# A change to a kernel

A Trainium2 kernel in raw Bass. Each change is traced through the code before it is run; then its result is given, and at the end why.

## The inputs

From the reference program:

~~~python
D_MODEL = 2048
BATCH = 1
SEQ = 512
DEPTH = 1
HEAD_DIM = 64
D_RWKV = 1024
D_FOX = D_MODEL - D_RWKV
H_RWKV = D_RWKV // HEAD_DIM
H_FOX = D_FOX // HEAD_DIM
D_DECAY_LORA = 64
D_AAA_LORA = 64
D_GATE_LORA = 160
D_FF = 4 * D_MODEL
D_PLE = 256
Q_BLOCK = 128
NORM_EPS = 1e-6
GN_EPS = 64e-5
N_SHIFT = 3 * D_RWKV + D_DECAY_LORA + D_AAA_LORA + D_GATE_LORA
D_IN = N_SHIFT + 3 * D_FOX + H_FOX
RWKV_SPLITS = [D_RWKV, 2 * D_RWKV, 3 * D_RWKV, 3 * D_RWKV + D_DECAY_LORA, 3 * D_RWKV + D_DECAY_LORA + D_AAA_LORA]
FOX_SPLITS = [D_FOX, 2 * D_FOX, 3 * D_FOX]
kernel_name = "hybrid_rwkv7_fox_parallel_heads"
_drawn_inputs = setup_inputs
def setup_inputs(seed: int = 0) -> dict:
    key = jax.random.key(seed)
    ks = jax.random.split(key, 32)
    f32 = jnp.float32
    def nrm(k, shape, scale):
        return jax.random.normal(k, shape, f32) * scale
    L = DEPTH
    return {
        "x": nrm(ks[0], (BATCH, SEQ, D_MODEL), 1.0),
        "p": nrm(ks[1], (DEPTH, BATCH, SEQ, D_PLE), 1.0),
        "norm_mix": 1.0 + nrm(ks[2], (L, D_MODEL), 0.02),
        "w_in": nrm(ks[3], (L, D_MODEL, D_IN), D_MODEL ** -0.5),
        "mu_shift": 0.5 + nrm(ks[4], (L, N_SHIFT), 0.1),
        "w0": nrm(ks[5], (L, D_RWKV), 0.5),
        "w2": nrm(ks[6], (L, D_DECAY_LORA, D_RWKV), D_DECAY_LORA ** -0.5),
        "a0": nrm(ks[7], (L, D_RWKV), 0.1),
        "a2": nrm(ks[8], (L, D_AAA_LORA, D_RWKV), D_AAA_LORA ** -0.5),
        "g2": nrm(ks[9], (L, D_GATE_LORA, D_RWKV), D_GATE_LORA ** -0.5),
        "k_k": 0.85 + nrm(ks[10], (L, D_RWKV), 0.02),
        "k_a": 1.0 + nrm(ks[11], (L, D_RWKV), 0.02),
        "r_k": nrm(ks[12], (L, H_RWKV, HEAD_DIM), 0.1),
        "gn_w": 1.0 + nrm(ks[13], (L, D_RWKV), 0.02),
        "gn_b": nrm(ks[14], (L, D_RWKV), 0.02),
        "b_f": 3.0 + nrm(ks[15], (L, H_FOX), 1.0),
        "q_norm": 1.0 + nrm(ks[16], (L, HEAD_DIM), 0.02),
        "k_norm": 1.0 + nrm(ks[17], (L, HEAD_DIM), 0.02),
        "w_out": nrm(ks[18], (L, D_MODEL, D_MODEL), D_MODEL ** -0.5),
        "norm_mlp": 1.0 + nrm(ks[19], (L, D_MODEL), 0.02),
        "w_ff1": nrm(ks[20], (L, D_MODEL, D_FF), D_MODEL ** -0.5),
        "w_ff2": nrm(ks[21], (L, D_FF, D_MODEL), D_FF ** -0.5),
        "norm_ple": 1.0 + nrm(ks[22], (L, D_MODEL), 0.02),
        "w_ple_gate": nrm(ks[23], (L, D_MODEL, D_MODEL), D_MODEL ** -0.5),
        "w_ple_proj": nrm(ks[24], (L, D_PLE, D_MODEL), D_PLE ** -0.5),
        "norm_final": 1.0 + nrm(ks[25], (D_MODEL,), 0.02),
    }
def setup_inputs(seed=0):
    import zlib
    import numpy as np
    out = dict(_drawn_inputs(seed))
    spreads = {}
    factors = {'norm_mix': 3.358,
     'a0': 2.994,
     'k_k': 200.0,
     'k_a': 5.58,
     'gn_w': 58.112,
     'gn_b': 62.768,
     'q_norm': 32.492,
     'k_norm': 37.654,
     'norm_mlp': 11.604,
     'norm_ple': 200.0,
     'norm_final': 20.369,
     'p': 8.0,
     'w_ple_gate': 8.0,
     'w_ple_proj': 8.0}
    for name, (base, spread) in spreads.items():
        noise = np.random.default_rng([zlib.crc32(name.encode()), seed]).standard_normal(out[name].shape)
        drawn = base * np.exp(spread * noise) if base else spread * noise
        out[name] = __import__('jax').numpy.asarray(drawn.astype(out[name].dtype))
    for name, factor in factors.items():
        out[name] = (out[name] * factor).astype(out[name].dtype)
    return out
~~~

## The kernel

This version passes the check below. Parts that the changes do not touch are left out, as marked.

~~~python
import numpy as np
from contextlib import ExitStack
import concourse.bass as bass
from concourse import mybir
F32 = mybir.dt.float32
F32R = mybir.dt.float32r
ALU = mybir.AluOpType
ACT = mybir.ActivationFunctionType
AX = mybir.AxisListType
P = 128
D = 2048
T = 512
KT = D // P
HD = 64
DR = 1024
NPAIR = DR // P
FF = 4 * D
FG = FF // D
DPLE = 256
C = 64
NC = T // C
N_SHIFT = 3 * DR + 64 + 64 + 160
EPS = 1e-6
GN_EPS = 64e-5
UK = KT // 2
NEG = -1e30
Z_TILES = 50
Z_PAIR = 6
Z_COLUMNS = (DR, 0, 2 * DR, N_SHIFT, N_SHIFT + DR, N_SHIFT + 2 * DR)
C_ID, C_ONE, C_MASK, C_LVL = 0, 128, 256, 384
C_BLK, C_HEAD, C_HEADT, C_CAUS = 768, 896, 898, 1026
C_EYE2, C_RESET = 1154, 1218
C_SPREAD = C_RESET + T
C_COLS = C_SPREAD + 4 * P
# ... lines 35 to 56 left out
def build(nc, x, p, norm_mix, w_in, mu_shift, w0, w2, a0, a2, g2, k_k, k_a, r_k, gn_w, gn_b, b_f, q_norm,
# ... lines 58 to 60 left out
    def sg(name):
        if name not in sems:
            sems[name] = ctx.enter_context(nc.semaphore(name))
        return sems[name]
    def sb(name, shape, where, dt=F32):
        n = 4
        for s in shape[1:]:
            n *= s
        t = nc.alloc_sbuf_tensor_at(name, shape, dt, offset=where[0])
        where[0] += (n + 63) // 64 * 64
        return t
# ... lines 72 to 91 left out
    def const(c, n, parts=slice(0, P)):
        return cst[parts, c:c + n]
    ident, ones, eye2 = const(C_ID, P), const(C_ONE, P), const(C_EYE2, C)
    head_of = const(C_HEAD, 2)
    acc = [nc.alloc_psum_tensor(f"acc{i}", [P, T], F32) for i in range(2)]
    bank = [nc.alloc_psum_tensor(f"bank{i}", [P, T], F32) for i in range(6)]
    def dram(name, shape):
        return nc.dram_tensor(name, shape, F32, kind="Internal").ap()
    z_d = dram("z_d", (Z_TILES, P, T))
    zo_d = dram("zo_d", (48, T))
    h_d = dram("h_d", (KT, P, T))
    ab_d = dram("ab_d", (NC, P, NPAIR, 4, C))
    v_d = dram("v_d", (NC, P, NPAIR, C))
    bonus_d = dram("bonus_d", (NPAIR, P, T))
    fox_d = dram("fox_d", (NPAIR, P, T))
# ... lines 107 to 114 left out
    N_PAR = len(rows) + 4 + 2
    def pc(name, i=0):
        return par[:, bass.ds(col[name] + i, 1)]
    def flat(a):
        if len(a.shape) == 3:
            a = a.rearrange("a h d -> a (h d)")
        return a.rearrange("(a n) -> a n", a=1) if len(a.shape) == 1 else a
    def w_view(w):
        return w.rearrange("a (k p) n -> p (a k) n", p=P)
# ... lines 124 to 150 left out
    t2 = sb("t2", [P, T], at)
    ab = sb("ab", [P, NC, 4, C], at)
    bon = sb("bon", [P, T], at)
    cq = sb("cq", [P, T // P, 16], at)
# ... lines 155 to 212 left out
    N_CLEAR = len(diagonals)
    H = NPAIR // 2
    gbank = [bank[0:4], acc + bank[4:6]]
    pairs = [slice(g * H, (g + 1) * H) for g in range(2)]
    def flat2(t):
        return t.rearrange("p a t -> p (a t)")
    def m3(b, n=NPAIR):
        return b.rearrange("p (n t) -> p n t", n=n)
    def half(g, k, parts=slice(0, P)):
        return m3(gbank[g][k][parts, 0:H * C], H)
# ... lines 223 to 225 left out
    sgb = sb("sgb", [32, T], keep)
    ec = sb("ec", [P, NPAIR, NC], keep)
    assert side_end <= h_end - 3 * 2048 - 256 - 2048, side_end - h_end
    assert keep[0] <= h_end and at[0] <= h_end - 3 * 2048 - 256 - 2048, (at[0], h_end)
# ... lines 230 to 235 left out
    NB = 4
# ... lines 237 to 254 left out
    Z_ODD = 2
    M_OUT = Z_TILES
    M_FF = M_OUT + KT
    M_GATE = M_FF + FG * 2 * KT
    M_END = M_GATE + KT
    logit_banks = [bank[2][:, 0:P], bank[2][:, P:3 * P], bank[3][:, 0:3 * P], bank[4][:, :]]
    prob_banks = [bank[0][:, :], bank[5][:, P:], bank[2][:, 0:2 * P], bank[5][:, 0:P]]
    with nc.Block() as block:
        @block.sync
        def _(sp):
            def unit(slot, src, n):
                sp.wait_ge(sg("w_split"), n + 1)
                sp.dma_start(w_raw[:, slot, :, :], src).then_inc(sg(f"w_landed{slot}"), 16)
            def stream(view, row, column, m, tiles, outer=0):
                with sp.Fori(0, tiles // 2) as i:
                    for b in range(2):
                        for s in range(2):
                            unit(s, view[:, row + s * UK:row + (s + 1) * UK, bass.ds(i * (2 * P) + (column + b * P), P)],
                                 i * 4 + outer + Z_ODD + 2 * m + 2 * b + s)
# ... lines 274 to 294 left out
            def pair_units(i, m, t):
                for s in range(2):
                    unit(s, w_in_v[:, s * UK:(s + 1) * UK, bass.ds(i * P + (Z_COLUMNS[t] + (m - 2) // Z_PAIR * P), P)],
                         i * (2 * Z_PAIR) + (Z_ODD + 2 * m + s))
            def load_pair(i):
# ... lines 300 to 304 left out
                for t, dst in enumerate((kin, rin, vin, qin, k_in)):
                    dst = dst[:, 1:] if t < 3 else dst[:, :]
                    sp.dma_start(dst, z_d[bass.ds(i * Z_PAIR + (2 + t), 1), :, :].rearrange("a p t -> (a p) t")).then_inc(sg("side_landed"), 16)
                sp.dma_start(wa_in[0:64, :], w2[0, :, bass.ds(i * P, P)]).then_inc(sg("side_landed"), 16)
# ... lines 309 to 312 left out
            def load_fox_v(i):
                sp.wait_ge(sg("ev_free1"), i * 48 + 80)
                sp.dma_start(v_in[:, :], z_d[bass.ds(i * Z_PAIR + 7, 1), :, :].rearrange("a p t -> (a p) t")).then_inc(sg("fv_landed"), 16)
# ... lines 316 to 340 left out
            def load_chunk(b, n, j=0):
                chunk = bass.ds(j * 2 + n, 1)
                a, be, ka, v, ar = loads[b]
                for hf in range(2):
                    ph = slice(hf * HD, (hf + 1) * HD)
                    for dst, kind in ((a, 0), (be, 2), (ka, 3)):
                        sp.dma_start(dst[ph, :, hf, :], ab_d[chunk, ph, :, kind, :].rearrange("a p n t -> (a p) n t")).then_inc(sg(f"chunk_landed{b}"), 16)
                    sp.dma_start(v[ph, :, hf, :], v_d[chunk, ph, :, :].rearrange("a p n t -> (a p) n t")).then_inc(sg(f"chunk_landed{b}"), 16)
                sp.dma_start(ar[:, :, :, :], ab_d[chunk, :, :, 0:2, :].rearrange("a p n k t -> (a p) n k t")).then_inc(sg(f"chunk_landed{b}"), 16)
# ... lines 350 to 352 left out
            for k in range(4):
                sp.dma_start(yb[:, 2 * k:2 * k + 2, :], bonus_d[2 * k:2 * k + 2, :, :].rearrange("n p t -> p n t")).then_inc(sg("output_landed"), 16)
            sp.dma_start(g2a[:, :], g2[0, 0:P, :]).then_inc(sg("output_landed"), 16)
            sp.dma_start(g2b[:, :], g2[0, P:P + 32, :]).then_inc(sg("output_landed"), 16)
            with sp.Fori(0, NC // 2 - 1) as j:
                for b in range(2):
                    sp.wait_ge(sg("y_multiplied"), j * 4 + (2 * b + 4))
                    load_chunk(b, b + 2, j)
            sp.wait_ge(sg("y_taken"), 2 * NC + 2)
            sp.wait_ge(sg("state_ready"), 2 * NC + 2)
            sp.wait_ge(sg("state_bd_ready_a"), 2 * NC + 2)
            sp.wait_ge(sg("state_bd_ready_b"), 2 * NC + 2)
            sp.dma_start(spread4[:, :, :], consts[0:8, C_SPREAD:C_SPREAD + 4 * P].rearrange("p (s n) -> p s n", s=4)).then_inc(sg("output_landed"), 16)
            for k in range(4):
                sp.dma_start(yf[:, 2 * k:2 * k + 2, :], fox_d[2 * k:2 * k + 2, :, :].rearrange("n p t -> p n t")).then_inc(sg("output_landed"), 16)
            for k in range(4):
                if k == 2:
# ... lines 370 to 374 left out
            with sp.Fori(0, FG) as g:
                for view, m0, row, cc in ((ff1_v, 0, 0, D), (ff2_v, KT, KT, 0)):
                    with sp.Fori(0, KT // 2) as i:
                        for b in range(2):
                            for s in range(2):
                                r0 = s * UK
                                src = (view[:, r0:r0 + UK, bass.ds(g * D + i * (2 * P) + b * P, P)] if cc else
                                       view[:, bass.ds(g * KT + r0, UK), bass.ds(i * (2 * P) + b * P, P)])
                                unit(s, src, g * (4 * KT) + i * 4 + (Z_ODD + 2 * (M_FF + m0) + 2 * b + s))
            def gate_units(n, i=0):
                for s in range(2):
                    unit(s, gate_v[:, s * UK:(s + 1) * UK, bass.ds(i * (2 * P) + n * P, P)], i * 4 + (Z_ODD + 2 * (M_GATE + n) + s))
# ... lines 387 to 389 left out
            def ple_weights(b, c0, n):
                sp.wait_ge(sg("ple_split"), n + 1)
                sp.dma_start(pw[:, b, :, :], ple_v[:, :, bass.ds(c0, P)]).then_inc(sg(f"ple_landed{b}"), 16)
# ... lines 393 to 407 left out
        def _(pe):
# ... lines 409 to 414 left out
            def gemm(dst, hi, lo, n, width=P, ready=None, beside=None):
                for s in range(2):
                    pe.wait_ge(sg("w_split"), n + s + 3)
                    for k in range(UK):
                        kt = s * UK + k
                        if ready is not None and k == 0:
                            pe.wait_ge(sg("operand_split"), ready + (UK if s == 0 else KT))
                        wh, wl = w_hi[:, s, k, 0:width], w_lo[:, s, k, 0:width]
                        mm(dst, wh, hi[:, kt, :], start=kt == 0, stop=False)
# ... lines 424 to 429 left out
            def tiles(m, count, hi, lo, ready=None, outer=0, after=None):
                with pe.Fori(0, count // 2) as i:
                    for b in range(2):
                        pe.wait_ge(sg("acc_taken"), i * 2 + outer + (m + b + 1))
                        gemm(acc[b][:, :], hi, lo, i * 4 + outer * 2 + (Z_ODD + 2 * m + 2 * b), ready=ready)
                        if after:
                            after(i, b)
            def spread_sumsq(n):
                pe.wait_ge(sg("squares_summed"), 2 + KT * (n + 1))
                mm(bank[3][:, :], ones, sumsq[:, :], start=True, stop=True).then_inc(sg("sumsq_spread"), 1)
# ... lines 440 to 456 left out
            def pair_tiles(i, m, beside):
                for t in range(Z_PAIR):
                    pe.wait_ge(sg("acc_taken"), i * Z_PAIR + (m + t + 1))
                    gemm(acc[t % 2][:, :], a_hi, a_lo, i * (2 * Z_PAIR) + (Z_ODD + 2 * (m + t)), beside=lambda u: beside(i, 2 * t + u))
            def once(i, at):
                if at == 8:
                    pe.wait_ge(sg("f_cumulated"), 1)
                    for q in range(T // P):
                        last = mm(bank[0][:, q * 16:(q + 1) * 16], f1[:, q * P:(q + 1) * P], ident[0:16, 0:16], start=True, stop=True)
                    last.then_inc(sg("c_transposed"), 1)
            def logits(i, k):
                ph = slice(k * HD, (k + 1) * HD)
                for q, dst in enumerate(logit_banks):
                    mm(dst, qh[ph, q * P:(q + 1) * P], kh[ph, 0:(q + 1) * P], start=True, stop=True).then_inc(sg("logits_done"), 1)
            def transpose_probs(i, k):
                pe.wait_ge(sg("probs_ready"), i * 2 + (k + 1))
                for j, dst in enumerate(prob_banks):
                    for q in range(j, T // P):
                        last = nc.tensor.transpose(dst[:, (q - j) * P:(q - j + 1) * P], pr[:, q, j * P:(j + 1) * P], ident)
                last.then_inc(sg("probs_t_done"), 1)
            def weigh_values(i, k):
                ph = slice(k * HD, (k + 1) * HD)
                pe.wait_ge(sg("probs_t_taken"), i * 2 + (k + 1))
                for j in range(T // P):
                    last = mm(bank[1][ph, j * P:], vtm[:, j, ph], prt[:, j, j * P:], start=j == 0, stop=j == T // P - 1)
                last.then_inc(sg("heads_done"), 1)
            def side(i, at):
                if at == 2:
                    pe.wait_ge(sg("side_landed"), i * 144 + 144)
                    pe.wait_ge(sg("fox_taken"), i + 1)
                    mm(bank[0][:, :], wa_in[0:64, :], tx[0:64, :], start=True, stop=True)
                    mm(bank[1][:, :], wa_in[64:128, :], tx[64:128, :], start=True, stop=True).then_inc(sg("lora_multiplied"), 1)
                    pe.wait_ge(sg("k_squares_ready"), i + 1)
                    pe.wait_ge(sg("qk_squares_ready"), i * 2 + 2)
                    for q in range(T // P):
                        for n, src in enumerate((t1[:, :], sq[:, 0, :], sq[:, 1, :])):
                            last = mm(bank[5][:, 6 * q + 2 * n:6 * q + 2 * n + 2], src[:, q * P:(q + 1) * P], head_of, start=True, stop=True)
                    last.then_inc(sg("head_sums_done"), 1)
                if at == 3.5:
                    pe.wait_ge(sg("head_inverse_ready"), i + 1)
                    for q in range(T // P):
                        last = mm(bank[5][0:6, q * P:(q + 1) * P], hr[:, 6 * q:6 * q + 6], ident, start=True, stop=True)
                    last.then_inc(sg("head_rows_done"), 1)
                if at == 4.5:
                    pe.wait_ge(sg("head_rows_ready"), i + 1)
                    for n in range(3):
                        last = mm(bank[2 + n][:, :], spread[:, n, :], hrt[0:6, :], start=True, stop=True)
                    last.then_inc(sg("head_spread"), 1)
                if at == 5:
                    pe.wait_ge(sg("fv_landed"), i * 16 + 16)
                    for q in range(T // P):
                        last = nc.tensor.transpose(bank[0][:, q * P:(q + 1) * P], v_in[:, q * P:(q + 1) * P], ident)
                    last.then_inc(sg("fv_done"), 1)
                if at == 6:
                    pe.wait_ge(sg("qk_ready"), i * 3 + 3)
                    logits(i, 0)
                if at == 8:
                    pe.wait_ge(sg("rk_ready"), i + 1)
                    mm(bank[1][:, :], const(C_BLK, P), t2[:, :], start=True, stop=True).then_inc(sg("bonus_summed"), 1)
                    pe.wait_ge(sg("fv_ready"), i + 1)
                    transpose_probs(i, 0)
                if at == 9:
                    pe.wait_ge(sg("bonus_taken"), i + 1)
                    weigh_values(i, 0)
                    logits(i, 1)
                if at == 11:
                    transpose_probs(i, 1)
                if at == 12:
                    weigh_values(i, 1)
            pair_tiles(0, 2, once)
            with pe.Fori(0, NPAIR - 1) as i:
                pair_tiles(i, 2 + Z_PAIR, side)
            for at in (2, 3.5, 4.5, 5, 6, 8, 9, 11, 12):
                side(NPAIR - 1, at)
            pe.wait_ge(sg("diagonals_cleared"), N_CLEAR)
            pe.wait_ge(sg("fox_taken"), NPAIR + 1)
            def each(g, dst, lhs, rhs, sem):
                for n in range(H):
                    last = mm(m3(dst, H)[:, n, :], lhs(g * H + n), rhs(g * H + n), start=True, stop=True)
                last.then_inc(sg(sem), 1)
            def chunk(j, b):
                abd, bbd, kbd, vbd, ars = loads[b]
                def wait(name, g, n, k):
                    pe.wait_ge(sg(name), j * (4 * n) + (2 * (b * n + k) - 1 + g))
                pe.wait_ge(sg(f"chunk_landed{b}"), 144 * j + 144)
                for k, src in enumerate((bbd, kbd)):
                    for g in range(2):
                        each(g, gbank[g][k][:, :], lambda n: flat2(src[:, n, :, :]), lambda n: flat2(ars[:, n, :, :]), "products_done")
                for k, src, free in ((2, bbd, "state_ready"), (3, kbd, "y_taken"), (0, vbd, "products_ready")):
                    for g in range(2):
                        if k:
                            wait(free, g, 1, 1)
                        else:
                            wait(free, g, 2, 1)
                        for n in range(H):
                            last = nc.tensor.transpose(gbank[g][k][:, n * P:(n + 1) * P], flat2(src[:, g * H + n, :, :]), ident)
                        last.then_inc(sg("transposes_done"), 1)
                for g in range(2):
                    wait("products_ready", g, 2, 2)
                    wait("x_bd_ready", g, 6, 1)
                    each(g, gbank[g][1][:, 0:H * C], lambda n: flat2(xbd[:, n, :, :]), lambda n: eye2, "xt0_done")
                for lv in range(1, 6):
                    for g in range(2):
                        wait("n_ready", g, 5, lv)
                        wait("xt_ready", g, 5, lv)
                        each(g, gbank[g][1][:, 0:H * C], lambda n: flat2(nbd[:, lv % 2, n, :, :]), lambda n: xt[:, n, :], "pt_done")
                    for g in range(2):
                        if lv == 1:
                            wait("transposes_taken", g, 3, 1)
                        wait("pt_ready_a", g, 5, lv)
                        wait("pt_ready_b", g, 5, lv)
                        each(g, gbank[g][2][:, 0:H * C], lambda n: flat2(ptbd[:, n, :, :]), lambda n: xs[:, n, :], "dx_done")
                    if lv < 5:
                        for g in range(2):
                            if lv == 1:
                                wait("transposes_taken", g, 3, 2)
                            wait("x_bd_ready", g, 6, lv)
                            each(g, gbank[g][3][:, 0:H * C], lambda n: flat2(xbd[:, n, :, :]), lambda n: pt[:, n, :], "dxt_done")
                for g in range(2):
                    wait("m_ready", g, 1, 1)
                    wait("v_stacked", g, 1, 1)
                    wait("state_ready", g, 1, 1)
                    for n in range(g * H, (g + 1) * H):
                        o = half(g, 0)[:, n % H, :]
                        mm(o, flat2(abd[:, n, :, :]), st[:, n, :], start=True, stop=False)
                        last = mm(o, flat2(mbd[:, n, :, :]), vst[:, n, :], start=False, stop=True)
                    last.then_inc(sg("r_done"), 1)
                for g in range(2):
                    wait("r_ready", g, 1, 1)
                    wait("x_bd_ready", g, 6, 6)
                    each(g, gbank[g][1][:, 0:H * C], lambda n: flat2(xbd[:, n, :, :]), lambda n: rr[:, n, :], "sa_done")
                for g in range(2):
                    wait("sa_ready_a", g, 1, 1)
                    wait("sa_ready_b", g, 1, 1)
                    for n in range(g * H, (g + 1) * H):
                        o = half(g, 2)[:, n % H, :]
                        mm(o, bt[:, n, :], sa[:, n, :], start=True, stop=False)
                        last = mm(o, ktm[:, n, :], vst[:, n, :], start=False, stop=True)
                    last.then_inc(sg("s_done"), 1)
                for g in range(2):
                    wait("state_bd_ready_a", g, 1, 1)
                    wait("state_bd_ready_b", g, 1, 1)
                    for n in range(g * H, (g + 1) * H):
                        o = half(g, 3)[:, n % H, :]
                        mm(o, flat2(stbd[:, n, :, :]), ars[:, n, 1, :], start=True, stop=False)
                        mm(o, flat2(sabd[:, n, :, :]), gb[:, n, 1, :], start=False, stop=False)
                        last = mm(o, vt[:, n, :], gk[:, n, 1, :], start=False, stop=True)
                    last.then_inc(sg("y_multiplied"), 1)
            with pe.Fori(0, NC // 2) as j:
                for b in range(2):
                    chunk(j, b)
            pe.wait_ge(sg("output_landed"), 16 * 11)
            pe.wait_ge(sg("y_taken"), 2 * NC + 2)
            for i in range(NPAIR // NB):
                for n in range(NB):
                    if i:
                        pe.wait_ge(sg("y_scaled"), NB * (i - 1) + n + 1)
                    mm(bank[n][:, :], const(C_BLK, P), y_all[:, NB * i + n, :], start=True, stop=True).then_inc(sg("mean_done"), 1)
                def gate(n):
                    if i:
                        pe.wait_ge(sg("y_finished"), NB * (i - 1) + n + 1)
                    f = slice((NB * i + n) * P, (NB * i + n + 1) * P)
                    mm(gate_banks[n][:, :], g2a[:, f], sga[:, :], start=True, stop=False)
                    mm(gate_banks[n][:, :], g2b[:, f], sgb[:, :], start=False, stop=True).then_inc(sg("gates_done"), 1)
                for n in range(NB - 1):
                    gate(n)
                if i:
                    pe.wait_ge(sg("y_finished"), NB * i)
                for n in range(NB):
                    pe.wait_ge(sg("y_squares_ready"), NB * i + n + 1)
                    for q in range(T // P):
                        last = mm(bank[5][:, 8 * q + 2 * n:8 * q + 2 * n + 2], squares[n][:, q * P:(q + 1) * P], head_of, start=True, stop=True)
                last.then_inc(sg("head_sums_done"), 1)
                pe.wait_ge(sg("head_inverse_ready"), NPAIR + i + 1)
                for q in range(T // P):
                    last = mm(bank[5][0:8, q * P:(q + 1) * P], hr[:, 8 * q:8 * q + 8], ident, start=True, stop=True)
                last.then_inc(sg("head_rows_done"), 1)
                pe.wait_ge(sg("head_rows_ready"), NPAIR + i + 1)
                for n in range(NB):
                    mm(bank[n][:, :], spread4[:, n, :], hrt[:, :], start=True, stop=True).then_inc(sg("head_spread"), 1)
                gate(NB - 1)
            pe.wait_ge(sg("operand_split"), 2 * KT)
            tiles(M_OUT, KT, a_hi, a_lo)
            spread_sumsq(1)
            with pe.Fori(0, FG) as g:
                tiles(M_FF, KT, b_hi, b_lo, ready=2 * KT, outer=g * (2 * KT))
                tiles(M_FF + KT, KT, a_hi, a_lo, ready=g * KT + 3 * KT, outer=g * (2 * KT))
            spread_sumsq(2)
            pe.wait_ge(sg("p_landed"), 16)
            for k in range(2):
                for q in range(T // P):
                    last = nc.tensor.transpose(bank[k][:, q * P:(q + 1) * P], p_in[:, q, k * P:(k + 1) * P], ident)
            last.then_inc(sg("p_transposed"), 1)
            pe.wait_ge(sg("p_split"), 1)
            def embed(i, b):
                pe.wait_ge(sg("ple_split"), 2 * i + b + 3)
                pe.wait_ge(sg("ple_taken"), 2 * i + b + 1)
                for k in range(2):
                    mm(bank[b][:, :], pw_hi[:, b, k, :], p_hi[:, k, :], start=k == 0, stop=False)
                    mm(bank[b][:, :], pw_hi[:, b, k, :], p_lo[:, k, :], start=False, stop=False)
                    last = mm(bank[b][:, :], pw_lo[:, b, k, :], p_hi[:, k, :], start=False, stop=k == 1)
                last.then_inc(sg("ple_done"), 1)
            tiles(M_GATE, KT, b_hi, b_lo, ready=(3 + FG) * KT, after=embed)
            spread_sumsq(3)
            with pe.Fori(0, KT // 2) as i:
                for b in range(2):
                    pe.wait_ge(sg("final_ready"), 2 * i + b + 1)
                    pe.wait_ge(sg("out_ready"), 2 * i + b + 1)
                    for q in range(T // P):
                        last = nc.tensor.transpose(bank[4 + b][:, q * P:(q + 1) * P], hn[:, b, q * P:(q + 1) * P], ident)
                    last.then_inc(sg("final_transposed"), 1)
        @block.scalar
        def _(act):
            act.sem_inc(sg("xt_taken"), 2)
            act.sem_inc(sg("y_taken"), 2)
            act.sem_inc(sg("state_bd_ready_a"), 2)
            act.sem_inc(sg("fox_taken"), 1)
            act.sem_inc(sg("fox_stored"), 16)
            act.sem_inc(sg("features_stored"), 48)
            act.sem_inc(sg("out_ready"), 2)
            A = nc.scalar.activation
            def settled():
                act.sem_inc(sg("act_waits_taken"), 1)
            def hi_unit(s, i, m, outer=0, a_turn=2):
                act.wait_ge(sg(f"w_landed{s}"), i * (16 * a_turn) + outer * 16 + 16 * (m + 3))
                act.wait_ge(sg("unit_done"), i * (2 * a_turn) + outer * 2 + (Z_ODD + 2 * m + s + 1))
                A(w_hi[:, s, :, :], w_raw[:, s, :, :], ACT.Copy).then_inc(sg("w_hi_ready"), 1)
            def next_units(i, m, outer=0):
                for s in range(2):
                    hi_unit(s, i, m + 1, outer)
            def fold(hi, gain, f, n, b, gains=True):
                act.wait_ge(sg("h_ready"), n + 1)
                if gains:
                    A(hi[:, bass.ds(f, 1), :], h[:, bass.ds(f, 1), :], ACT.Copy, scale=pc(gain, f)).then_inc(sg("operand_hi_ready"), 1)
                act.wait_ge(sg("squares_summed"), n + 1)
                settled()
                A(sq[:, b:b + 1, :], h[:, bass.ds(f, 1), :], ACT.Square).then_inc(sg("squares_ready"), 1)
            def root(n):
                act.wait_ge(sg("mean_square_ready"), n + 1)
                A(tmp[:, :], tmp[:, :], ACT.Sqrt).then_inc(sg("rms_ready"), 1)
            act.wait_ge(sg("parameters_transposed"), 1)
            A(par[:, :], bank[0][:, 0:160], ACT.Copy).then_inc(sg("parameters_ready"), 1)
            act.wait_ge(sg("parameters_ready"), 1)
            with act.Fori(0, KT // 2) as i:
                for b in range(2):
                    act.wait_ge(sg("x_transposed"), 2 * i + b + 3)
                    settled()
                    A(h[:, bass.ds(2 * i + b, 1), :], bank[1 + b][:, :].rearrange("p (a t) -> p a t", a=1), ACT.Copy).then_inc(sg("h_ready"), 1)
                    act.wait_ge(sg("h_ready"), 2 * i + b + 1)
                    act.sem_inc(sg("xt_taken"), 1)
                    fold(a_hi, "norm_mix", 2 * i + b, 2 * i + b, b)
            for s in range(2):
                act.wait_ge(sg(f"w_landed{s}"), 32)
                act.wait_ge(sg("unit_done"), s + 1)
                A(w_hi[:, s, :, 0:48], w_raw[:, s, :, 0:48], ACT.Copy).then_inc(sg("w_hi_ready"), 1)
            next_units(0, -1)
            root(0)
            def stage(m, count, outer=0, body=None, peel=False):
                with act.Fori(0, count // 2) as i:
                    for b in range(2):
                        next_units(i, m + b, outer)
                        if body:
                            body(i, b)
            stage(0, 2)
            def pair_tiles(i, m, beside):
                for t in range(Z_PAIR):
                    for s in range(2):
                        hi_unit(s, i, m + t + 1, a_turn=Z_PAIR)
                        beside(i, 2 * t + s + 1)
            def once(i, at):
                if at == 5:
                    act.wait_ge(sg("lora_shifted"), 1)
                    A(tx[0:64, :], t1[0:64, :], ACT.Tanh)
                    A(tx[64:128, :], t1[64:128, :], ACT.Copy)
                    act.wait_ge(sg("lora_shifted"), 2)
                    A(sga[:, :], t2[:, :], ACT.Sigmoid)
                    act.wait_ge(sg("lora_shifted"), 3)
                    A(sgb[:, :], ks[0:32, :], ACT.Sigmoid).then_inc(sg("lora_features_ready"), 1)
                if at == 6:
                    act.wait_ge(sg("f_prepared"), 1)
                    A(f2[:, :], f2[:, :], ACT.Exp, scale=-1.0).then_inc(sg("f_exp"), 1)
                    act.wait_ge(sg("f_exp"), 1)
                    A(f2[:, :], f2[:, :], ACT.Ln, bias=cst[0:16, C_ONE:C_ONE + 1]).then_inc(sg("f_log"), 1)
                if at == 8:
                    act.wait_ge(sg("c_ready"), 1)
                    act.dma_start(c_d, f3[:, :]).then_inc(sg("c_stored"), 16)
                    act.wait_ge(sg("c_transposed"), 1)
                    A(cq[:, :, :], bank[0][:, 0:64].rearrange("p (q n) -> p q n", q=4), ACT.Copy).then_inc(sg("cq_ready"), 1)
            def exps(i, k):
                for q in range(T // P):
                    act.wait_ge(sg("logits_max_ready"), i * 8 + (4 * k + q + 1))
                    w = pr[:, q, 0:(q + 1) * P]
                    A(w, w, ACT.Exp, bias=nmx[:, q:q + 1], accum_out=rsum[:, q:q + 1]).then_inc(sg("exp_ready"), 1)
            def normalize(i, k):
                act.wait_ge(sg("sums_inverted"), i * 2 + (k + 1))
                for q in range(T // P):
                    w = pr[:, q, 0:(q + 1) * P]
                    last = A(w, w, ACT.Copy, scale=rinv[:, q:q + 1])
                last.then_inc(sg("probs_ready"), 1)
            def take_probs(i, k):
                act.wait_ge(sg("probs_t_done"), i * 2 + (k + 1))
                if k:
                    act.wait_ge(sg("heads_done"), i * 2 + 1)
                for j, src in enumerate(prob_banks):
                    last = A(prt[:, j, j * P:], src, ACT.Copy)
                last.then_inc(sg("probs_t_taken"), 1)
            def side(i, at):
                if at == 1:
                    act.wait_ge(sg("side_landed"), i * 144 + 144)
# ... lines 766 to 781 left out
                if at == 4:
                    act.wait_ge(sg("exps_ready"), i * 3 + 1)
                    settled()
                    A(ec[:, bass.ds(i, 1), :], e_in[:, :].rearrange("p (a c t) -> p a c t", a=1, c=NC)[:, :, :, C - 1], ACT.Copy).then_inc(sg("ends_ready"), 1)
                if at == 5:
                    act.wait_ge(sg("fv_done"), i + 1)
# ... lines 788 to 794 left out
                if at == 9:
                    act.wait_ge(sg("features_made"), i + 1)
                    act.dma_start(ab_d[:, :, bass.ds(i, 1), :, :].rearrange("c p a k t -> p c (a k t)"), ab[:, :, :, :].rearrange("p c k t -> p c (k t)")).then_inc(sg("features_stored"), 16)
                    act.dma_start(v_d[:, :, bass.ds(i, 1), :].rearrange("c p a t -> p c (a t)"), vs[:, :].rearrange("p (c t) -> p c t", c=NC)).then_inc(sg("features_stored"), 16)
                    act.dma_start(bonus_d[bass.ds(i, 1), :, :].rearrange("a p t -> (a p) t"), bon[:, :]).then_inc(sg("features_stored"), 16)
                    exps(i, 1)
# ... lines 801 to 815 left out
            def chunk(j, b):
                def wait(name, g, n, k):
                    act.wait_ge(sg(name), j * (4 * n) + (2 * (b * n + k) - 1 + g))
                lo = slice(0, HD)
                def transposed(k):
                    dst = (bt, ktm, vt)[k]
                    for g in range(2):
                        wait("transposes_done", g, 3, k + 1)
                        A(dst[:, pairs[g], :], m3(gbank[g][(2, 3, 0)[k]][:, :], H), ACT.Copy).then_inc(sg("transposes_taken"), 1)
                def x_on_diagonal(g):
                    A(xbd[0:HD, pairs[g], 0, :], xs[0:HD, pairs[g], :], ACT.Copy)
                    A(xbd[HD:P, pairs[g], 1, :], xs[HD:P, pairs[g], :], ACT.Copy).then_inc(sg("x_bd_ready"), 1)
                for g in range(2):
                    wait("x_ready", g, 6, 1)
                    x_on_diagonal(g)
                transposed(0)
                for lv in range(1, 6):
                    for g in range(2):
                        wait("pt_done", g, 5, lv)
                        A(ptbd[lo, pairs[g], 0, :], half(g, 1, lo), ACT.Copy)
                        A(pt[lo, pairs[g], :], half(g, 1, lo), ACT.Copy).then_inc(sg("pt_ready_a"), 1)
                    if lv < 3:
                        transposed(lv)
                    for g in range(2):
                        wait("x_ready", g, 6, lv + 1)
                        if lv < 5:
                            wait("dxt_done", g, 4, lv)
                        x_on_diagonal(g)
                for g in range(2):
                    wait("sa_done", g, 1, 1)
                    wait("y_multiplied", g, 1, 1)
                    A(sabd[lo, pairs[g], 0, :], half(g, 1, lo), ACT.Copy)
                    A(sa[lo, pairs[g], :], half(g, 1, lo), ACT.Copy).then_inc(sg("sa_ready_a"), 1)
                for g in range(2):
                    wait("y_multiplied", g, 1, 2)
                    settled()
                    A(y_all[:, pairs[g], bass.ds(j * (2 * C) + b * C, C)], half(g, 3), ACT.Copy).then_inc(sg("y_taken"), 1)
                    wait("state_ready", g, 1, 2)
                    A(stbd[lo, pairs[g], 0, :], st[lo, pairs[g], :], ACT.Copy).then_inc(sg("state_bd_ready_a"), 1)
            with act.Fori(0, NC // 2) as j:
                for b in range(2):
                    chunk(j, b)
            for i in range(NPAIR // NB):
# ... lines 859 to 865 left out
                if i == 0:
                    act.wait_ge(sg("output_landed"), 16 * 11)
                for n in range(NB):
                    A(a_hi[:, NPAIR + NB * i + n, :], yf[:, NB * i + n, :], ACT.Copy).then_inc(sg("operand_hi_ready"), 1)
# ... lines 870 to 877 left out
            def hidden(g):
                def body(i, b):
                    act.wait_ge(sg("relu_squared"), 2 * i + g * KT + (b + 1))
                    settled()
                    A(a_hi[:, bass.ds(2 * i + b, 1), :], sq[:, b:b + 1, :], ACT.Copy).then_inc(sg("operand_hi_ready"), 1)
                return body
# ... lines 884 to 894 left out
            def gated(i, b):
                act.wait_ge(sg("gate_scaled"), 2 * i + (b + 1))
                A(gt[:, b, :], ev[:, b, :], ACT.Sigmoid).then_inc(sg("gate_ready"), 1)
                fold(None, None, 2 * i + b, 2 * i + (b + 3 * KT), b, gains=False)
            def ple_units(i, b):
                act.wait_ge(sg(f"ple_landed{b}"), i * 16 + 16)
                act.wait_ge(sg("ple_done"), i * 2 + b + 1)
                A(pw_hi[:, b, :, :], pw[:, b, :, :], ACT.Copy).then_inc(sg("ple_hi_ready"), 1)
# ... lines 903 to 920 left out
        def _(dve):
            V = nc.vector
# ... lines 923 to 926 left out
            def then(ins):
                ins.then_inc(sg("dve_chain"), 1)
                chain[0] += 1
                dve.wait_ge(sg("dve_chain"), chain[0] + (chain[1] * chain[2] if chain[2] else 0))
            def chained(i, steps):
                chain[1], chain[2] = i, steps
                return chain[0] + steps
            def unchained(turns, end):
                assert end == chain[0], f"steps a turn: {chain[0] - end + chain[2]}"
                chain[0] += chain[2] * (turns - 1)
                chain[1], chain[2] = 0, 0
            def lo_unit(s, n, width=P):
                dve.wait_ge(sg("w_hi_ready"), n + 1)
                V.tensor_tensor(w_lo[:, s, :, 0:width], w_raw[:, s, :, 0:width], w_hi[:, s, :, 0:width].bitcast(F32),
                                ALU.subtract).then_inc(sg("w_split"), 1)
            def next_units(i, m, outer=0):
                for s in range(2):
                    lo_unit(s, i * 4 + outer * 2 + (Z_ODD + 2 * (m + 1) + s))
            def fold(hi, lo, gain, f, n):
                dve.wait_ge(sg("operand_hi_ready"), n + 1)
                V.scalar_tensor_tensor(lo[:, bass.ds(f, 1), :], h[:, bass.ds(f, 1), :], pc(gain, f), hi[:, bass.ds(f, 1), :].bitcast(F32),
                                       ALU.mult, ALU.subtract).then_inc(sg("operand_split"), 1)
            def invert_rms(n):
                dve.wait_ge(sg("sumsq_spread"), n + 1)
                V.tensor_scalar(tmp[:, :], bank[3][:, :], 1.0 / D, EPS, ALU.mult, ALU.add).then_inc(sg("mean_square_ready"), 1)
                dve.wait_ge(sg("rms_ready"), n + 1)
                then(V.reciprocal(rstd[:, :], tmp[:, :]))
            def stage(m, count, outer=0, body=None):
                with dve.Fori(0, count // 2) as i:
                    for b in range(2):
                        next_units(i, m + b, outer)
                        dve.wait_ge(sg("unit_done"), i * 4 + outer * 2 + (2 + Z_ODD + 2 * (m + b + 1)))
                        body(i, b)
# ... lines 960 to 969 left out
            def project(i, b):
                for part in range(2):
                    dve.wait_ge(sg(f"ev_free{part}"), 16)
                V.tensor_tensor(ev[:, b, :], acc[b][:, :], rstd[:, :], ALU.mult).then_inc(sg("acc_taken"), 1)
            stage(0, 2, body=project)
            def pair_tiles(i, m, beside):
                for t in range(Z_PAIR):
                    b = t % 2
                    for s in range(2):
                        lo_unit(s, i * (2 * Z_PAIR) + (Z_ODD + 2 * (m + t + 1) + s))
                        if s:
                            dve.wait_ge(sg("unit_done"), i * (2 * Z_PAIR) + (2 + Z_ODD + 2 * (m + t + 1)))
                            dve.wait_ge(sg(f"ev_free{b}"), i * 48 + 16 * ((m + t) // 2 + 1))
                            V.tensor_tensor(ev[:, b, :], acc[b][:, :], rstd[:, :], ALU.mult).then_inc(sg("acc_taken"), 1)
                        beside(i, 2 * t + s + 1)
            def shift(dst, src, mu, parts=P):
                then(V.tensor_tensor(dif[0:parts, :], src[0:parts, 0:T], src[0:parts, 1:], ALU.subtract))
                return V.scalar_tensor_tensor(dst, dif[0:parts, :], mu[0:parts, :], src[0:parts, 1:], ALU.mult, ALU.add)
# ... lines 988 to 1013 left out
            def by_chunk(t):
                return t[:, :].rearrange("p (c t) -> p c t", c=NC)
            def logits(i, k):
                for q, src in enumerate(logit_banks):
                    w = (q + 1) * P
                    dve.wait_ge(sg("logits_done"), i * 8 + (4 * k + max(q, 1) + 1))
                    if k and q == 0:
                        dve.wait_ge(sg("probs_t_done"), i * 2 + 1)
                    then(V.scalar_tensor_tensor(pr[:, q, 0:w], src, cq[:, q, bass.ds(i * 2 + k, 1)], ncb[:, k, 0:w], ALU.add, ALU.add))
                    then(V.tensor_tensor(pr[:, q, q * P:w], pr[:, q, q * P:w], const(C_CAUS, P), ALU.add))
                    then(V.reduce_max(mx[:, q:q + 1], pr[:, q, 0:w], AX.X))
                    V.tensor_scalar(nmx[:, q:q + 1], mx[:, q:q + 1], -1.0, None, ALU.mult).then_inc(sg("logits_max_ready"), 1)
            def invert_sums(i, k):
                dve.wait_ge(sg("exp_ready"), i * 8 + (4 * k + 4))
                V.reciprocal(rinv[:, :], rsum[:, :]).then_inc(sg("sums_inverted"), 1)
# ... lines 1029 to 1084 left out
            for at in range(1, 13):
                side(NPAIR - 1, at)
            dve.sem_inc(sg("state_ready"), 2)
            dve.sem_inc(sg("state_bd_ready_b"), 2)
            def chunk(j, b):
                def wait(name, g, n, k):
                    dve.wait_ge(sg(name), j * (4 * n) + (2 * (b * n + k) - 1 + g))
                hi = slice(HD, P)
                def masked(g, dst, k):
                    wait("products_done", g, 2, k + 1)
                    V.tensor_tensor(dst[:, pairs[g], :, :].rearrange("p n a t -> p n (a t)"), m3(gbank[g][k][:, :], H),
                                    const(C_MASK, P)[:, None, :].broadcast_to([P, H, P]), ALU.mult).then_inc(sg("products_ready"), 1)
                for g in range(2):
                    masked(g, gb, 0)
                    wait("products_ready", g, 2, 1)
                    then(V.tensor_tensor(xs[:, pairs[g], :], gb[:, pairs[g], 0, :], const(C_LVL, C)[:, None, :].broadcast_to([P, H, C]), ALU.mult))
                    V.tensor_tensor(xs[:, pairs[g], :], xs[:, pairs[g], :], eye2[:, None, :].broadcast_to([P, H, C]), ALU.add).then_inc(sg("x_ready"), 1)
                for g in range(2):
                    masked(g, gk, 1)
                for g in range(2):
                    wait("xt0_done", g, 1, 1)
                    V.tensor_copy(xt[:, pairs[g], :], half(g, 1)).then_inc(sg("xt_ready"), 1)
                for lv in range(1, 6):
                    for g in range(2):
                        wait("pt_done", g, 5, lv)
                        V.tensor_copy(ptbd[hi, pairs[g], 1, :], half(g, 1, hi))
                        V.tensor_copy(pt[hi, pairs[g], :], half(g, 1, hi)).then_inc(sg("pt_ready_b"), 1)
                    for g in range(2):
                        wait("dx_done", g, 5, lv)
                        wait("x_bd_ready", g, 6, lv)
                        wait("x_ready", g, 6, lv)
                        V.tensor_tensor(xs[:, pairs[g], :], xs[:, pairs[g], :], half(g, 2), ALU.add).then_inc(sg("x_ready"), 1)
                    if lv < 5:
                        for g in range(2):
                            wait("dxt_done", g, 4, lv)
                            wait("xt_ready", g, 5, lv)
                            V.tensor_tensor(xt[:, pairs[g], :], xt[:, pairs[g], :], half(g, 3), ALU.add).then_inc(sg("xt_ready"), 1)
                for g in range(2):
                    wait("r_done", g, 1, 1)
                    V.tensor_copy(rr[:, pairs[g], :], half(g, 0)).then_inc(sg("r_ready"), 1)
                for g in range(2):
                    wait("sa_done", g, 1, 1)
                    V.tensor_copy(sabd[hi, pairs[g], 1, :], half(g, 1, hi))
                    V.tensor_copy(sa[hi, pairs[g], :], half(g, 1, hi)).then_inc(sg("sa_ready_b"), 1)
                for g in range(2):
                    wait("s_done", g, 1, 1)
                    then(V.tensor_tensor(sn[:, pairs[g], :], st[:, pairs[g], :], half(g, 2), ALU.add))
                    wait("state_bd_ready_a", g, 1, 1)
                    V.tensor_tensor(st[:, pairs[g], :], sn[:, pairs[g], :], ec[:, pairs[g], bass.ds(j * 2 + b, 1)].broadcast_to([P, H, C]),
                                    ALU.mult).then_inc(sg("state_ready"), 1)
                for g in range(2):
                    wait("y_multiplied", g, 1, 2)
                    wait("state_ready", g, 1, 2)
                    V.tensor_copy(stbd[hi, pairs[g], 1, :], st[hi, pairs[g], :]).then_inc(sg("state_bd_ready_b"), 1)
            dve.wait_ge(sg("diagonals_cleared"), N_CLEAR)
            dve.wait_ge(sg("fox_stored"), 16 * NPAIR + 16)
            with dve.Fori(0, NC // 2) as j:
                end = chained(j, 8)
                for b in range(2):
                    chunk(j, b)
            unchained(NC // 2, end)
            dve.wait_ge(sg("state_bd_ready_b"), 2 * NC + 2)
            for i in range(NPAIR // NB):
                for n in range(NB):
# ... lines 1149 to 1173 left out
            def grow(i, b, n):
                V.tensor_tensor(h[:, bass.ds(2 * i + b, 1), :], h[:, bass.ds(2 * i + b, 1), :], acc[b][:, :].rearrange("p (a t) -> p a t", a=1),
                                ALU.add).then_inc(sg("acc_taken"), 1)
            def grown(hi, lo, gain, n_h, n_op, n_acc):
                def body(i, b):
                    grow(i, b, None)
                    dve.wait_ge(sg("acc_taken"), 2 * i + (n_acc + b + 3))
                    dve.sem_inc(sg("h_ready"), 1)
                    fold(hi, lo, gain, 2 * i + b, 2 * i + (b + n_op))
                return body
# ... lines 1184 to 1186 left out
            def hidden(g):
                def body(i, b):
                    V.scalar_tensor_tensor(ev[:, b, :], acc[b][:, :], 0.0, rstd[:, :], ALU.max, ALU.mult).then_inc(sg("acc_taken"), 1)
                    dve.wait_ge(sg("acc_taken"), 2 * i + g * (2 * KT) + (M_FF + b + 3))
                    V.tensor_tensor(sq[:, b, :], ev[:, b, :], ev[:, b, :], ALU.mult).then_inc(sg("relu_squared"), 1)
                    dve.wait_ge(sg("operand_hi_ready"), 2 * i + g * KT + (b + 3 * KT + 1))
                    V.tensor_tensor(a_lo[:, bass.ds(2 * i + b, 1), :], sq[:, b:b + 1, :], a_hi[:, bass.ds(2 * i + b, 1), :].bitcast(F32),
                                    ALU.subtract).then_inc(sg("operand_split"), 1)
                return body
# ... lines 1196 to 1203 left out
            def ple_unit(n, b):
                dve.wait_ge(sg("ple_hi_ready"), n + 1)
                V.tensor_tensor(pw_lo[:, b, :, :], pw[:, b, :, :], pw_hi[:, b, :, :].bitcast(F32), ALU.subtract).then_inc(sg("ple_split"), 1)
            def gated(i, b):
                n = 2 * i + b
                dve.wait_ge(sg("unit_done"), i * 4 + (2 + Z_ODD + 2 * (M_GATE + b + 1)))
                V.tensor_tensor(ev[:, b, :], acc[b][:, :], rstd[:, :], ALU.mult).then_inc(sg("acc_taken"), 1)
                dve.wait_ge(sg("acc_taken"), 2 * i + (M_GATE + b + 3))
                dve.sem_inc(sg("gate_scaled"), 1)
                dve.wait_ge(sg("gate_ready"), n + 1)
                dve.wait_ge(sg("ple_done"), n + 3)
                V.tensor_tensor(gt[:, b, :], gt[:, b, :], bank[b][:, :], ALU.mult).then_inc(sg("ple_taken"), 1)
                dve.wait_ge(sg("ple_taken"), n + 3)
                V.tensor_tensor(h[:, bass.ds(n, 1), :], h[:, bass.ds(n, 1), :], gt[:, b:b + 1, :], ALU.add).then_inc(sg("h_ready"), 1)
# ... lines 1218 to 1236 left out
        def _(pool):
            G = nc.gpsimd
            pool.sem_inc(sg("squares_summed"), 2)
            G.memset(prow[:, :, :], 0.0).then_inc(sg("rows_cleared"), 1)
            def sums(n):
                if n:
                    pool.wait_ge(sg("sumsq_spread"), n)
                G.memset(sumsq[:, :], 0.0).then_inc(sg("sumsq_cleared"), 1)
                pool.wait_ge(sg("sumsq_cleared"), n + 1)
                with pool.Fori(0, KT // 2) as i:
                    for b in range(2):
                        pool.wait_ge(sg("squares_ready"), 2 * i + (n * KT + b + 1))
                        G.tensor_tensor(sumsq[:, :], sumsq[:, :], sq[:, b, :], ALU.add).then_inc(sg("squares_summed"), 1)
                        pool.wait_ge(sg("squares_summed"), 2 * i + (n * KT + b + 3))
# ... lines 1251 to 1272 left out
            def chunk(j, b):
                def wait(name, g, n, k):
                    pool.wait_ge(sg(name), j * (4 * n) + (2 * (b * n + k) - 1 + g))
                def level(lv):
                    for g in range(2):
                        if lv > 2:
                            wait("pt_done", g, 5, lv - 2)
                        else:
                            wait("products_ready", g, 2, 1)
                        for ph, a in halves:
                            last = G.tensor_tensor(nbd[ph, lv % 2, pairs[g], a, :], gb[ph, pairs[g], 0, :],
                                                   const(C_LVL + lv * C, C, ph)[:, None, :].broadcast_to([64, H, C]), ALU.mult)
                        last.then_inc(sg("n_ready"), 1)
                level(1)
                level(2)
                for g in range(2):
                    wait("products_ready", g, 2, 2)
                    pool.sem_inc(sg("pool_waits_taken"), 1)
                    for ph, a in halves:
                        last = G.tensor_copy(mbd[ph, pairs[g], a, :], gk[ph, pairs[g], 0, :])
                    last.then_inc(sg("m_ready"), 1)
                level(3)
                level(4)
                for g in range(2):
                    wait("transposes_taken", g, 3, 3)
                    pool.sem_inc(sg("pool_waits_taken"), 1)
                    for ph, a in halves:
                        last = G.tensor_copy(vst[ph, pairs[g], :], vt[ph, pairs[g], a * C:(a + 1) * C])
                    last.then_inc(sg("v_stacked"), 1)
                level(5)
            with pool.Fori(0, NC // 2) as j:
                for b in range(2):
                    chunk(j, b)
            pool.wait_ge(sg("n_ready"), 10 * NC)
            for n in (1, 2, 3):
                sums(n)
    ctx.close()
_INS = ["x", "p", "norm_mix", "w_in", "mu_shift", "w0", "w2", "a0", "a2", "g2", "k_k", "k_a", "r_k", "gn_w", "gn_b",
        "b_f", "q_norm", "k_norm", "w_out", "norm_mlp", "w_ff1", "w_ff2", "norm_ple", "w_ple_gate", "w_ple_proj",
        "norm_final"]
def kernel(**inputs):
# ... lines 1314 to 1317 left out
    for name in _INS + ["consts"]:
        a = constants() if name == "consts" else np.ascontiguousarray(inputs[name])
        arrays[f"in_{name}"] = a
        args.append(nc.dram_tensor(f"in_{name}", a.shape, mybir.dt.from_np(a.dtype), kind="ExternalInput").ap())
    args.append(nc.dram_tensor("out", (1, T, D), F32, kind="ExternalOutput").ap())
# ... lines 1323 to 1326 left out
~~~

## The check

Each version is built for the chip and then run in the instruction-level simulator with its race detector on. The run must end, and the outputs must be finite and agree with the reference within bounds. A version can fail by a data race, a semaphore race, a deadlock, NaN or inf, wrong values, a read of memory that it has not written, or a refusal by the build. The simulator fills memory that was never written with NaN and refuses most reads of bytes that still belong to an earlier tile. The race detector takes semaphore waits and drains, with what follows from them, as order. Queue order serves between TensorE's matmuls and transposes, except in the row-tile case below; on another engine it does not order a compute instruction's write after an earlier compute instruction's read, whatever the distance. It also counts as data races, when nothing orders them, two engines on one PSUM bank and 32-partition quadrant, reads included; two matmuls from different row tiles of one tiling mode into one bank and quadrant; and two Pool instructions in which different Q7 cores both read or both write the same 16 partitions, the cores being counted from each operand's start partition. A wait on an engine's compute instruction covers its earlier compute instructions. Most reads of SBUF or PSUM bytes last written under another tensor's name are refused, padding included.

## Change 1, to the kernel above

~~~diff
--- before.py
+++ after.py
@@ -605,7 +605,7 @@
             with pe.Fori(0, NC // 2) as j:
                 for b in range(2):
                     chunk(j, b)
-            pe.wait_ge(sg("output_landed"), 16 * 11)
+            pe.wait_ge(sg("output_landed"), 16 * 6)
             pe.wait_ge(sg("y_taken"), 2 * NC + 2)
             for i in range(NPAIR // NB):
                 for n in range(NB):
@@ -615,6 +615,8 @@
                 def gate(n):
                     if i:
                         pe.wait_ge(sg("y_finished"), NB * (i - 1) + n + 1)
+                    else:
+                        pe.wait_ge(sg("state_ready"), 2 * NC + 2)
                     f = slice((NB * i + n) * P, (NB * i + n + 1) * P)
                     mm(gate_banks[n][:, :], g2a[:, f], sga[:, :], start=True, stop=False)
                     mm(gate_banks[n][:, :], g2b[:, f], sgb[:, :], start=False, stop=True).then_inc(sg("gates_done"), 1)
@@ -632,6 +634,7 @@
                     last = mm(bank[5][0:8, q * P:(q + 1) * P], hr[:, 8 * q:8 * q + 8], ident, start=True, stop=True)
                 last.then_inc(sg("head_rows_done"), 1)
                 pe.wait_ge(sg("head_rows_ready"), NPAIR + i + 1)
+                pe.wait_ge(sg("output_landed"), 16 * 11)
                 for n in range(NB):
                     mm(bank[n][:, :], spread4[:, n, :], hrt[:, :], start=True, stop=True).then_inc(sg("head_spread"), 1)
                 gate(NB - 1)
~~~

### Trace

1. The diff, hunk by hunk.
 - Hunk 1: PE's wait before the output stage goes from `16 * 11` (176) to `16 * 6` (96) on `output_landed`.
 - Hunk 2: in `gate(n)`, for i = 0, a new PE wait `state_ready` >= 2 * NC + 2 = 18 (NC = 512 / 64 = 8). It precedes the matmuls that read `g2a`, `g2b`, `sga`, `sgb` and write `gate_banks[n]`.
 - Hunk 3: a wait `output_landed` >= 176 before the `spread4` matmuls into `bank[0..3]`, in both turns of i (NPAIR // NB = 2).

2. Who increments `output_landed`. On SP, in order: four loads of `yb` from `bonus_d` (64), `g2a` (80), `g2b` (96). After the chunk loop come `spread4` (112) and four loads of `yf` (176). That makes eleven DMAs on one semaphore. The count 6 matches yb + g2a + g2b, and 11 matches all of them.

3. Hunk 2: can `state_ready` reach 18? DVE does `dve.sem_inc(sg("state_ready"), 2)` and then two increments per chunk for 8 chunks, so 2 + 16 = 18. No printed line of the output stage raises it further. The last increments need `s_done` and `state_bd_ready_a`, both of which precede PE's output stage or come from ACT without a need of PE's later work. No deadlock arises. The wait covers DVE's last `half(g, 2)` reads of bank[2] and acc/bank[4..5]. `gate_banks` is defined in lines left out, so its exact banks cannot be checked.

4. Hunk 3: can 176 be reached before PE's head spread? SP's later five loads wait for `y_taken` 18, `state_ready` 18, `state_bd_ready_a` 18 and `state_bd_ready_b` 18. All come from ACT and DVE after the last chunk (for instance 2 + 2 * 8 = 18), and none needs the mean or gate matmuls. So the loads are issued and the wait is met. In turn i = 1 it is already met. `spread4` is first read after this wait, so that read is covered. No hang.

5. `y_all` at the first mean matmul: `pe.wait_ge(sg("y_taken"), 2 * NC + 2)` still stands, so ACT's writes into `y_all` and its reads of bank[3] are covered. Closed.

6. Hunk 1: does 96 mean that the first six loads landed? PE reaches the wait after issuing the last chunk's matmuls. SP issues `spread4` once the four semaphores stand at 18. Is that issue ordered after PE's wait was taken? The 18th `y_taken` needs the last `y_multiplied`, which PE issues before its wait on `output_landed`. Nothing SP waits on comes after PE's wait. So the five later DMAs can increment while PE still sits at that wait.

7. Could SP be held until the first six landed? Between `g2b` and `spread4` SP waits on `y_multiplied` and the four semaphores. `chunk` on PE, ACT, DVE and Pool, as printed, waits on `chunk_landed{b}` and engine semaphores, never on `output_landed`. The chunk loads have their own semaphores. So no printed wait on `output_landed` holds the later five loads until the first six have landed.

8. Does queue order supply it? The Trainium skill's DMA page says completion is not FIFO per issuing engine, and that with DMAs in flight sharing one semaphore, a later one's early engine increments can fill an earlier one's count. HWDGE may even post part of the 16 at once. With five loads at 80 + `spread4` at 16, the value 96 is reached with `g2b` still in flight. Different increments can therefore meet the wait for 96.

9. Consequence in data: `gate(0)` reads `g2a[:, f]` and `g2b[:, f]` relying on this wait; the 176 wait comes only after the first three gates. Those reads would then be unordered with the DMA writes. That is a second fault, met after the wait itself. In the old code the 176 total needed every one of the eleven, so the set was unambiguous.

10. In the simulated schedule the first six loads probably land long before, so values would likely be right, and no NaN follows. The race detector judges order, not luck. The ambiguous wait for 96 stands on PE ahead of any `g2a` read, so it ranks first; the unordered `g2a`/`g2b` reads rank second. The forecast is a semaphore race on `output_landed`.

Verdict before the run: it fails with a semaphore race (chance of passing: 8 in 100).

### Result

The version passed the check.

## Why change 1 passed

A near version failed with a data race:

~~~text
PsumBankConflict: PSUM bank conflict (core 0): PE WRITE(bank4) and the earlier DVE READ(bank4) both use PSUM bank 6, partitions 0-31, and nothing orders them: the earlier instruction is DVE instruction #1153 and engine PE is only synchronized with DVE instructions through #1152.
Prior Instruction I-5879 : DVE TensorTensor wait:S[s_done]>=R[DVE_tmp_5668] out=[dt.float32@sn_145_set+256:[[512, 128], [1, 256]]] in=[dt.float32@st_128_set+256:[[512, 128], [1, 256]], dt.float32@bank4_set:[[512, 128], [1, 256]]] op=AluOpType.add  update:S[dve_chain]++1
[cut]
~~~

From that version to this one:

~~~diff
--- before.py
+++ after.py
@@ -616,4 +616,6 @@
                     if i:
                         pe.wait_ge(sg("y_finished"), NB * (i - 1) + n + 1)
+                    else:
+                        pe.wait_ge(sg("state_ready"), 2 * NC + 2)
                     f = slice((NB * i + n) * P, (NB * i + n + 1) * P)
                     mm(gate_banks[n][:, :], g2a[:, f], sga[:, :], start=True, stop=False)
~~~

The place that breaks most easily is PE's first write to bank4 after the last chunk. `gbank[1]` is `acc + bank[4:6]`, so `half(1, 2)` is bank4, and DVE's last read of it is the `sn` addition for g = 1.

The kernel before the change was safe through SP, which issued the last five loads only after `state_ready` reached 18; PE's wait for 176 inherited that. With 96 the link is gone. `y_taken` >= 18 is not enough: ACT increments it for g = 1 after waiting for `state_ready` 17, which covers g = 0 only.

The near version lacks the `else` wait. Its message names this TensorTensor, on `s_done`, reading `st` and bank4 into `sn`, as DVE #1153, with PE synchronized through #1152. The PE write is likely a gate matmul, `gate_banks` being left out. The added wait for 18 follows the g = 1 read and orders it. The bank rule comes from the message and the check.

The count 96 also passed. An increment that a wait did not count is safe when it is ordered after the wait or after the increments that the wait counted. Step 6 leaves the second way, so likely the checker has the first six completions ordered before the later five increments. The Trainium skill's DMA page says completion is not FIFO per issuing engine. The chip is not run.

The trace in hindsight. The conclusion drawn in steps 7 and 8, that 96 can be met with `g2b` in flight, went wrong for this checker; step 6 is true, since nothing SP waits on comes after PE's wait. Step 7 says `chunk` waits on `chunk_landed{b}`, then drops it because "the chunk loads have their own semaphores". Those loads in SP's loop are issued after `g2b`; PE waits for them, and `y_multiplied`, `y_taken` and then SP's issue of `spread4` follow. That chain orders `spread4` after the chunk loads landed; it would make 96 unambiguous only if the first six loads had landed by then too. Step 8 is right that queue order by itself does not supply the order; whether the page's hazard arises here on the chip is not settled. Step 9's second fault falls with it: the passing version has those same `g2a` and `g2b` reads behind 96, unflagged. Step 10's forecast of a semaphore race on `output_landed` was false with them.

Step 3 missed what hunk 2 repairs. It called the wait a cover for bank[2] and "acc/bank[4..5]"; `half(g, 2)` is bank[2] and bank4 only, and bank[2] was already covered through `wait("state_ready", g, 1, 2)` in ACT. Asking what 176 had implied through SP's four waits would have shown the need.

To carry over. When a wait is lowered or moved later, list what the old count implied through the waits its issuing engine made first, and check that each still reaches every PSUM bank rewritten in between. Settle separately whether the partial DMA count rests on queue order.
